# A change to a kernel

A Trainium2 kernel in Tile. Each change is traced through the code before it is run; then its result is given, and at the end why.

## The reference

~~~python
import numpy as np
def setup_inputs():
    batch, n_heads, seq, head_dim = 8, 12, 1024, 64
    return {
        "attn_weights": np.random.randn(batch, n_heads, seq, seq).astype(np.float32),
        "v": np.random.randn(batch, n_heads, seq, head_dim).astype(np.float32),
    }
def reference(attn_weights: np.ndarray, v: np.ndarray) -> np.ndarray:
    return np.einsum('bhqs,bhsd->bhqd', attn_weights, v).astype(np.float32)
import numpy as _np_drawn
_drawn = setup_inputs
def setup_inputs():
    _np_drawn.random.seed(5946337)
    return _drawn()
~~~

## The kernel

This version passes the check below.

~~~python
from contextlib import ExitStack
import concourse.bass as bass
import concourse.tile as tile
from concourse import bass_utils, mybir
from concourse.bass import ds, ts
from concourse._compat import with_exitstack
@with_exitstack
def kernel_body(
    ctx: ExitStack,
    tc: tile.TileContext,
    attn_weights: bass.AP,
    v: bass.AP,
    out: bass.AP,
):
    nc = tc.nc
    fp32 = mybir.dt.float32
    bf16 = mybir.dt.bfloat16
    PE = mybir.EngineType.PE
    B, H, Q, S = attn_weights.shape
    D = v.shape[-1]
    NH = B * H
    P = 128
    VH = 4
    VP = P // VH
    G = Q // VP // 2
    GH = G // 2
    HP = P // 2
    KW = S // (2 * P)
    SB = S // P
    VB = S // VP // SB
    NV = NH // VH
    NU = 2 * NV
    LOOPED = NV - 1
    HELD = 4
    HELD_FROM = LOOPED - HELD
    BY_SYNC = HELD_FROM + 2
    NO = HELD + 2
    pieces_of = {
        NU - 2: [(0, GH), (GH, GH)],
        NU - 1: [(0, 4), (4, 4), (8, 4), (12, 4)],
    }
    attn_q = attn_weights.rearrange("b (hq four) (p r) s -> (b hq) (four p) (r s)", four=VH, p=VP)
    attn_p = attn_weights.rearrange("b (hp two) (p g) s -> (b hp) (two p) (g s)", two=2, p=HP)
    out_q = out.rearrange("b (hq four) (p r) d -> (b hq) (four p) (r d)", four=VH, p=VP)
    out_p = out.rearrange("b (hp two) (p g) d -> (b hp) (two p) g d", two=2, p=HP)
    v_g = v.rearrange("b (hq four) (p r) d -> (b hq) (four p) (r d)", four=VH, p=VP)
    def on_dve(g):
        return g % 8 in (0, 2, 4, 5, 7)
    def count_of(g):
        return sum(on_dve(x) == on_dve(g) for x in range(g + 1))
    PER_DVE = sum(on_dve(g) for g in range(G))
    PER_ACT = G - PER_DVE
    with tc.tile_critical(no_gpsimd_drain=True):
        sem = tc.alloc_semaphore
        sb = lambda name, shape, dt: nc.alloc_sbuf_tensor(name, shape, dt).ap()
        ident = sb("ident", [P, P], fp32)
        spread = sb("spread", [P, VB, P], bf16)
        abf = [sb(f"abf{i}", [P, G, S], bf16) for i in range(2)]
        at = sb("at", [P, G, KW, P, 2], bf16)
        v32 = sb("v32", [P, VB, SB * D], fp32)
        vr = sb("vr", [P, VB, SB * D], bf16)
        vbf = sb("vbf", [P, SB, VH, D], bf16)
        ot = sb("ot", [P, GH, P], fp32)
        osb = [sb(f"osb{i}", [P, 2 * G, D], fp32) for i in range(NO)]
        osb_last = [sb(f"osb_last{i}", [P, G, D], fp32) for i in range(2)]
        bank = [nc.alloc_psum_tensor(f"bank{i}", [P, 512], fp32).ap() for i in range(8)]
        pt = [b.rearrange("p (k j) -> p k j", k=KW) for b in bank[:4]]
        po = bank[4:6]
        px = bank[6:8]
        s_abf = [sem(f"s_abf{i}") for i in range(2)]
        s_piece = {
            (n, k): (s_abf[n % 2], 16 * (n // 2 + 1)) if k == 0 else (sem(f"s_piece{n}_{k}"), 16)
            for n in pieces_of
            for k in range(len(pieces_of[n]))
        }
        s_v0, s_v = sem("s_v0"), sem("s_v")
        s_osb = [sem(f"s_osb{i}") for i in range(NO)]
        s_end = sem("s_end")
        s_t = {True: sem("s_t_dve"), False: sem("s_t_act")}
        s_sp = [sem("s_sp_dve"), sem("s_sp_act")]
        s_m = [sem("s_m_dve"), sem("s_m_act")]
        s_back = sem("s_back")
        s_cp = [sem(f"s_cp{g}") for g in range(G - 4)]
        s_last = [sem("s_last_dve"), sem("s_last_act")]
        s_ot = [sem(f"s_ot{h}") for h in range(2)]
        s_vbf = [sem(f"s_vbf{h}") for h in range(2)]
        s_out, s_fin = sem("s_out"), [sem("s_fin0"), sem("s_fin1")]
        s_memset, s_const, s_vr = sem("s_memset"), sem("s_const"), sem("s_vr")
        pe = nc.tensor
        def transpose_g(a, g, n):
            if g >= 4:
                pe.wait_ge(s_cp[g - 4], n)
            words = a[:, g].bitcast(fp32).rearrange("p (c k) -> p k c", k=KW)
            for k in range(KW):
                last = pe.matmul(
                    out=pt[g % 4][:, k],
                    lhsT=words[:, k],
                    rhs=ident,
                    is_transpose=True,
                    start=(k == 0),
                    stop=(k == KW - 1),
                )
            last.then_inc(s_t[on_dve(g)])
        def spread_v(heads, banks):
            for h, ps in zip(heads, banks):
                rows = ds(h * VP, VP)
                for b in range(VB):
                    last = pe.matmul(
                        out=ps,
                        lhsT=spread[rows, b],
                        rhs=vr[rows, b],
                        start=(b == 0),
                        stop=(b == VB - 1),
                    )
                last.then_inc(s_sp[h % 2])
        def transpose_back():
            for k in range(2):
                for j in range(4):
                    last = pe.matmul(
                        out=px[k][:, ds(j * P, P)],
                        lhsT=ot[:, 4 * k + j],
                        rhs=ident,
                        is_transpose=True,
                        start=(j == 0),
                        stop=(j == 3),
                    )
                last.then_inc(s_back)
        def multiply(outs, h, half, np_, col):
            n = 0
            for kw in range(KW):
                for par in range(2):
                    last = pe.matmul(
                        out=outs,
                        lhsT=vbf[:, 2 * kw + par, h],
                        rhs=at[:, ds(half * GH, GH), kw, ds(col * np_, np_), par],
                        start=(n == 0),
                        stop=(n == SB - 1),
                    )
                    n += 1
            return last
        def wait_both(s, n):
            for x in s:
                pe.wait_ge(x, n)
        def pe_unit(i, n, loaded, it):
            pe.wait_ge(*loaded)
            for g in range(G):
                transpose_g(abf[i], g, n)
            wait_both(s_ot, n)
            if i == 0:
                pe.wait_ge(s_vr, it)
                spread_v(range(VH), po + px)
                wait_both(s_vbf, it * 2)
            transpose_back()
            wait_both(s_last, n)
            for hp in range(2):
                for h in range(2):
                    for half in range(2):
                        outs = po[hp][ds(half * D, D), ds(h * GH * VP, GH * VP)]
                        last = multiply(outs, 2 * hp + h, half, VP, 2 * hp + h)
                last.then_inc(s_m[hp])
        def pair_half(t, half):
            for h in range(2):
                last = multiply(po[h][ds(half * D, D)], 2 * t + h, half, HP, h)
                if half == 1:
                    last.then_inc(s_m[h])
        pe.wait_ge(s_const, 1 + VH)
        with nc.Fori(1, LOOPED + 1, 1, engines=(PE,)) as it:
            loaded = pe.snap(it * 16)
            second = pe.snap(it * 2)
            first = pe.snap(second - 1)
            pe_unit(0, first, (s_abf[0], loaded), it)
            pe_unit(1, second, (s_abf[1], loaded), it)
        for t in range(2):
            n = NU - 2 + t
            starts = {g0: k for k, (g0, gn) in enumerate(pieces_of[n])}
            for g in range(G):
                if g in starts:
                    pe.wait_ge(*s_piece[n, starts[g]])
                if t == 1 and g == 12:
                    wait_both(s_vbf, n + 1)
                    pair_half(t, 0)
                transpose_g(abf[t], g, n + 1)
                if g == (G - 1 if t == 0 else 3):
                    wait_both(s_ot, n + 1)
                    if t == 0:
                        pe.wait_ge(s_vr, NV)
                    spread_v((2 * t, 2 * t + 1), po)
                    transpose_back()
            if t == 0:
                wait_both(s_vbf, n + 1)
            wait_both(s_last, n + 1)
            for half in range(t, 2):
                pair_half(t, half)
        wait_both(s_ot, NU + 1)
        transpose_back()
        def engine(dve):
            eng = nc.vector if dve else nc.scalar
            copy = nc.vector.tensor_copy if dve else nc.scalar.copy
            per = PER_DVE if dve else PER_ACT
            e = 0 if dve else 1
            spreads = 0
            def spread_copy(h, ps):
                nonlocal spreads
                spreads += 1
                eng.wait_ge(s_sp[e], spreads)
                copy(
                    out=vbf[:, :, h], in_=ps.rearrange("p (k d) -> p k d", k=SB)
                ).then_inc(s_vbf[e])
            def back_copy(n, k):
                if n < NU - 2:
                    if n % 2 == 0 and k == 0 and n // 2 >= NO:
                        eng.wait_ge(s_osb[n // 2 % NO], 16 * (n // 2 // NO))
                    rows = osb[n // 2 % NO][:, ds(n % 2 * G, G)]
                else:
                    rows = osb_last[n % 2]
                halves = rows.rearrange("p (half j) d -> p half j d", half=2)
                eng.wait_ge(s_back, 2 * (n + 1) + k + 1)
                return copy(
                    out=halves[:, :, ds(4 * k, 4)].rearrange("p half j d -> p j half d"),
                    in_=px[k].rearrange("p (j half d) -> p j half d", half=2, d=D),
                )
            def middle(n):
                if n < NU - 2:
                    if n % 2 == 0:
                        spread_copy(e, po[e])
                        spread_copy(2 + e, px[e])
                else:
                    spread_copy(2 * (n % 2) + e, po[e])
                if not dve and n > 0:
                    back_copy(n - 1, 0)
                    back_copy(n - 1, 1).then_inc(s_out)
            for n in range(NU):
                for g in range(G):
                    if on_dve(g) == dve:
                        eng.wait_ge(s_t[dve], n * per + count_of(g))
                        ins = copy(
                            out=at[:, g].rearrange("c k j two -> c (k j two)"),
                            in_=bank[g % 4].bitcast(bf16),
                        )
                        if g < G - 4:
                            ins.then_inc(s_cp[g])
                        elif g == (G - 1 if dve else G - 2):
                            ins.then_inc(s_last[e])
                    if g == 3 and n == NU - 1:
                        middle(n)
                if n < NU - 1:
                    middle(n)
                eng.wait_ge(s_m[e], n + 1)
                if n < NU - 2:
                    o = ot.rearrange("c j (h p) -> c h j p", h=VH)[:, ds(2 * e, 2)]
                    x = po[e].rearrange("c (h j p) -> c h j p", h=2, j=GH)
                else:
                    o = ot.rearrange("c j (h p) -> c h j p", h=2)[:, e]
                    x = po[e].rearrange("c (j p) -> c j p", j=GH)
                copy(out=o, in_=x).then_inc(s_ot[e])
            back_copy(NU - 1, 1 - e).then_inc(s_fin[1 - e])
        nc.vector.memset(ident, 0.0).then_inc(s_memset)
        nc.vector.memset(spread, 0.0).then_inc(s_memset)
        for h in range(2):
            nc.vector.memset(ot[:, :, ds(h * HP, HP)], 0.0).then_inc(s_ot[h])
        nc.vector.wait_ge(s_v0, 16)
        nc.vector.tensor_copy(out=vr, in_=v32).then_inc(s_vr)
        engine(True)
        engine(False)
        pool = nc.gpsimd
        def load_attn(n):
            for k, (g0, gn) in enumerate(pieces_of.get(n, [(0, G)])):
                if n < NU - 2:
                    in_ = attn_q[n // 2][:, ds(n % 2 * G * S, G * S)]
                else:
                    in_ = attn_p[n][:, ds(g0 * S, gn * S)]
                pool.dma_start(
                    out=abf[n % 2][:, ds(g0, gn)].rearrange("p g s -> p (g s)"), in_=in_
                ).then_inc(s_abf[n % 2] if k == 0 else s_piece[n, k][0], 16)
        def load_v(iv):
            pool.dma_start(
                out=vr.rearrange("p b x -> p (b x)"), in_=v_g[iv]
            ).then_inc(s_v, 16)
        def store(q, by_sync=False):
            eng = nc.sync if by_sync else pool
            eng.wait_ge(s_out, 2 * q + 2)
            eng.dma_start(
                out=out_q[q],
                in_=osb[q % NO].rearrange("p r d -> p (r d)"),
                **({} if by_sync else {"single_packet": True}),
            ).then_inc(s_end if by_sync else s_osb[q % NO], 16)
        load_attn(0)
        load_attn(1)
        pool.wait_ge(s_memset, 2)
        pool.affine_select(
            out=ident,
            in_=ident,
            compare_op=mybir.AluOpType.not_equal,
            fill=1.0,
            base=0,
            pattern=[[-1, P]],
            channel_multiplier=1,
        ).then_inc(s_const)
        for h in range(VH):
            pool.wait_ge(s_const, h + 1)
            pool.affine_select(
                out=spread[ds(h * VP, VP)],
                in_=spread[ds(h * VP, VP)],
                compare_op=mybir.AluOpType.not_equal,
                fill=1.0,
                base=0,
                pattern=[[1, VB], [-1, P]],
                channel_multiplier=VB,
            ).then_inc(s_const)
        for n in range(NU - 2):
            pool.wait_ge(s_t[True], (n + 1) * PER_DVE)
            load_attn(n + 2)
            if n % 2 == 0:
                q = n // 2
                for s in s_sp:
                    pool.wait_ge(s, 2 * q + 2)
                load_v(q + 1)
                if 0 < q <= HELD_FROM:
                    store(q - 1)
        for q in range(HELD_FROM, BY_SYNC):
            store(q)
        pool.drain()
        nc.sync.dma_start(out=v32.rearrange("p b x -> p (b x)"), in_=v_g[0]).then_inc(s_v0, 16)
        for iv in range(1, NV):
            nc.sync.wait_ge(s_v, 16 * iv)
            nc.sync.sem_inc(s_vr)
        nc.sync.wait_ge(*s_piece[NU - 1, len(pieces_of[NU - 1]) - 1])
        for q in range(BY_SYNC, LOOPED):
            store(q, by_sync=True)
        nc.sync.wait_ge(s_out, NU - 1)
        nc.sync.dma_start(out=out_p[NU - 2], in_=osb_last[0]).then_inc(s_end, 16)
        for k in range(2):
            nc.sync.wait_ge(s_fin[k], 1)
            gs = [x.rearrange("p (half g) d -> p half g d", half=2)[:, :, ds(4 * k, 4)]
                  for x in (out_p[NU - 1], osb_last[1])]
            nc.sync.dma_start(out=gs[0], in_=gs[1]).then_inc(s_end, 16)
        for q in range(BY_SYNC - NO, BY_SYNC):
            nc.sync.wait_ge(s_osb[q % NO], 16 * (q // NO + 1))
        nc.sync.wait_ge(s_end, 16 * (LOOPED - BY_SYNC + 3))
_INS = ['attn_weights', 'v']
_OUTS = [((8, 12, 1024, 64), 'float32')]
def kernel(**inputs):
    import numpy as _np
    import concourse.bacc as _bacc
    import concourse.tile as _tile
    from concourse import mybir as _mybir
    from concourse.bass_utils import run_bass_kernel_spmd as _run
    nc = _bacc.Bacc("TRN2", target_bir_lowering=False, num_devices=1)
    arrays, args = {}, []
    for name in _INS:
        a = _np.ascontiguousarray(inputs[name])
        if a.dtype.kind in "iu":
            a = a.astype(_np.int64)
        arrays[f"in_{name}_dram"] = a
        args.append(nc.dram_tensor(f"in_{name}_dram", a.shape, _mybir.dt.from_np(a.dtype), kind="ExternalInput").ap())
    for i, (shape, dtype) in enumerate(_OUTS):
        dt = _mybir.dt.from_np(_np.dtype(dtype))
        args.append(nc.dram_tensor(f"out_{i}_dram", shape, dt, kind="ExternalOutput").ap())
    with _tile.TileContext(nc) as tc:
        kernel_body(tc, *args)
    r = _run(nc, [arrays], core_ids=[0])
    got = tuple(r.results[0][f"out_{i}_dram"] for i in range(len(_OUTS)))
    return got[0]
~~~

## The check

Each version is built for the chip and then run in the instruction-level simulator with its race detector on. The run must end, and the outputs must be finite and agree with the reference within bounds. A version can fail by a data race, a semaphore race, a deadlock, NaN or inf, wrong values, a read of memory that it has not written, or a refusal by the build. The simulator fills memory that was never written with NaN and refuses most reads of bytes that still belong to an earlier tile. Tile gives a tile its slot at its first write; tiles of one tag take their slots in the order in which the code first writes them, while other ready work may be reordered; a deadlock over slots is found when the kernel is built. The race detector takes semaphore waits and drains, with what follows from them, as order. Queue order serves between TensorE's matmuls and transposes, except in the row-tile case below; on another engine it does not order a compute instruction's write after an earlier compute instruction's read, whatever the distance. It also counts as data races, when nothing orders them, two engines on one PSUM bank and 32-partition quadrant, reads included; two matmuls from different row tiles of one tiling mode into one bank and quadrant; and two Pool instructions in which different Q7 cores both read or both write the same 16 partitions, the cores being counted from each operand's start partition. A wait on an engine's compute instruction covers its earlier compute instructions. Most reads of SBUF or PSUM bytes last written under another tensor's name are refused, padding included.

## Change 1, to the kernel above

~~~diff
--- before.py
+++ after.py
@@ -15,7 +15,7 @@
     nc = tc.nc
     fp32 = mybir.dt.float32
     bf16 = mybir.dt.bfloat16
-    PE = mybir.EngineType.PE
+    PE, DVE, ACT = (getattr(mybir.EngineType, x) for x in ("PE", "DVE", "Activation"))
     B, H, Q, S = attn_weights.shape
     D = v.shape[-1]
     NH = B * H
@@ -34,11 +34,14 @@
     HELD = 4
     HELD_FROM = LOOPED - HELD
     BY_SYNC = HELD_FROM + 2
-    NO = HELD + 2
+    BY_EIGHTS = HELD_FROM // 2
+    NO = 2 + LOOPED - 2 * BY_EIGHTS
     pieces_of = {
         NU - 2: [(0, GH), (GH, GH)],
-        NU - 1: [(0, 4), (4, 4), (8, 4), (12, 4)],
+        NU - 1: [(0, 4), (4, 4), (8, 4), (12, 2), (14, 2)],
     }
+    def slot(q):
+        return q % 2 if q < 2 * BY_EIGHTS else q - 2 * BY_EIGHTS + 2
     attn_q = attn_weights.rearrange("b (hq four) (p r) s -> (b hq) (four p) (r s)", four=VH, p=VP)
     attn_p = attn_weights.rearrange("b (hp two) (p g) s -> (b hp) (two p) (g s)", two=2, p=HP)
     out_q = out.rearrange("b (hq four) (p r) d -> (b hq) (four p) (r d)", four=VH, p=VP)
@@ -86,6 +89,7 @@
         s_vbf = [sem(f"s_vbf{h}") for h in range(2)]
         s_out, s_fin = sem("s_out"), [sem("s_fin0"), sem("s_fin1")]
         s_memset, s_const, s_vr = sem("s_memset"), sem("s_const"), sem("s_vr")
+        s_free = sem("s_free")
         pe = nc.tensor
         def transpose_g(a, g, n):
             if g >= 4:
@@ -113,8 +117,8 @@
                         stop=(b == VB - 1),
                     )
                 last.then_inc(s_sp[h % 2])
-        def transpose_back():
-            for k in range(2):
+        def transpose_back(parts=(0, 1)):
+            for k in parts:
                 for j in range(4):
                     last = pe.matmul(
                         out=px[k][:, ds(j * P, P)],
@@ -125,14 +129,14 @@
                         stop=(j == 3),
                     )
                 last.then_inc(s_back)
-        def multiply(outs, h, half, np_, col):
+        def multiply(outs, h, half, np_, col, j0=0, jn=GH):
             n = 0
             for kw in range(KW):
                 for par in range(2):
                     last = pe.matmul(
                         out=outs,
                         lhsT=vbf[:, 2 * kw + par, h],
-                        rhs=at[:, ds(half * GH, GH), kw, ds(col * np_, np_), par],
+                        rhs=at[:, ds(half * GH + j0, jn), kw, ds(col * np_, np_), par],
                         start=(n == 0),
                         stop=(n == SB - 1),
                     )
@@ -158,11 +162,12 @@
                         outs = po[hp][ds(half * D, D), ds(h * GH * VP, GH * VP)]
                         last = multiply(outs, 2 * hp + h, half, VP, 2 * hp + h)
                 last.then_inc(s_m[hp])
-        def pair_half(t, half):
+        def multiply_pair(t, j0, jn):
             for h in range(2):
-                last = multiply(po[h][ds(half * D, D)], 2 * t + h, half, HP, h)
-                if half == 1:
-                    last.then_inc(s_m[h])
+                for half in range(2):
+                    outs = po[h][ds(half * D, D), ds(j0 * HP, jn * HP)]
+                    last = multiply(outs, 2 * t + h, half, HP, h, j0, jn)
+                last.then_inc(s_m[h])
         pe.wait_ge(s_const, 1 + VH)
         with nc.Fori(1, LOOPED + 1, 1, engines=(PE,)) as it:
             loaded = pe.snap(it * 16)
@@ -174,11 +179,12 @@
             n = NU - 2 + t
             starts = {g0: k for k, (g0, gn) in enumerate(pieces_of[n])}
             for g in range(G):
+                if t == 1 and g == 12:
+                    wait_both(s_vbf, n + 1)
+                    wait_both(s_cp[10:12], n + 1)
+                    multiply_pair(t, 0, 4)
                 if g in starts:
                     pe.wait_ge(*s_piece[n, starts[g]])
-                if t == 1 and g == 12:
-                    wait_both(s_vbf, n + 1)
-                    pair_half(t, 0)
                 transpose_g(abf[t], g, n + 1)
                 if g == (G - 1 if t == 0 else 3):
                     wait_both(s_ot, n + 1)
@@ -188,72 +194,100 @@
                     transpose_back()
             if t == 0:
                 wait_both(s_vbf, n + 1)
-            wait_both(s_last, n + 1)
-            for half in range(t, 2):
-                pair_half(t, half)
+                wait_both(s_last, n + 1)
+                multiply_pair(t, 0, GH)
         wait_both(s_ot, NU + 1)
-        transpose_back()
+        transpose_back((0,))
+        wait_both(s_last, NU)
+        multiply_pair(1, 4, 4)
+        wait_both(s_ot, NU + 2)
+        transpose_back((1,))
         def engine(dve):
             eng = nc.vector if dve else nc.scalar
             copy = nc.vector.tensor_copy if dve else nc.scalar.copy
             per = PER_DVE if dve else PER_ACT
             e = 0 if dve else 1
-            spreads = 0
-            def spread_copy(h, ps):
-                nonlocal spreads
-                spreads += 1
-                eng.wait_ge(s_sp[e], spreads)
+            def spread_copy(h, ps, count):
+                eng.wait_ge(s_sp[e], count)
                 copy(
                     out=vbf[:, :, h], in_=ps.rearrange("p (k d) -> p k d", k=SB)
                 ).then_inc(s_vbf[e])
-            def back_copy(n, k):
+            def back_copy(rows, k, count, half=None):
+                eng.wait_ge(s_back, count)
+                to = rows.rearrange("p (half j) d -> p j half d", half=2)[:, ds(4 * k, 4)]
+                from_ = px[k].rearrange("p (j half d) -> p j half d", half=2, d=D)
+                if half is not None:
+                    to, from_ = to[:, :, half], from_[:, :, half]
+                return copy(out=to, in_=from_)
+            def rows_of(n):
                 if n < NU - 2:
-                    if n % 2 == 0 and k == 0 and n // 2 >= NO:
-                        eng.wait_ge(s_osb[n // 2 % NO], 16 * (n // 2 // NO))
-                    rows = osb[n // 2 % NO][:, ds(n % 2 * G, G)]
-                else:
-                    rows = osb_last[n % 2]
-                halves = rows.rearrange("p (half j) d -> p half j d", half=2)
-                eng.wait_ge(s_back, 2 * (n + 1) + k + 1)
-                return copy(
-                    out=halves[:, :, ds(4 * k, 4)].rearrange("p half j d -> p j half d"),
-                    in_=px[k].rearrange("p (j half d) -> p j half d", half=2, d=D),
+                    return osb[slot(n // 2)][:, ds(n % 2 * G, G)]
+                return osb_last[n % 2]
+            def back_copies(rows, count, free=None):
+                if free is not None:
+                    eng.wait_ge(s_free, free)
+                for k in range(2):
+                    last = back_copy(rows, k, count + k + 1)
+                last.then_inc(s_out)
+            def copy_g(g, count):
+                eng.wait_ge(s_t[dve], count)
+                ins = copy(
+                    out=at[:, g].rearrange("c k j two -> c (k j two)"),
+                    in_=bank[g % 4].bitcast(bf16),
                 )
-            def middle(n):
-                if n < NU - 2:
-                    if n % 2 == 0:
-                        spread_copy(e, po[e])
-                        spread_copy(2 + e, px[e])
-                else:
-                    spread_copy(2 * (n % 2) + e, po[e])
-                if not dve and n > 0:
-                    back_copy(n - 1, 0)
-                    back_copy(n - 1, 1).then_inc(s_out)
-            for n in range(NU):
-                for g in range(G):
-                    if on_dve(g) == dve:
-                        eng.wait_ge(s_t[dve], n * per + count_of(g))
-                        ins = copy(
-                            out=at[:, g].rearrange("c k j two -> c (k j two)"),
-                            in_=bank[g % 4].bitcast(bf16),
-                        )
-                        if g < G - 4:
-                            ins.then_inc(s_cp[g])
-                        elif g == (G - 1 if dve else G - 2):
-                            ins.then_inc(s_last[e])
-                    if g == 3 and n == NU - 1:
-                        middle(n)
-                if n < NU - 1:
-                    middle(n)
-                eng.wait_ge(s_m[e], n + 1)
-                if n < NU - 2:
-                    o = ot.rearrange("c j (h p) -> c h j p", h=VH)[:, ds(2 * e, 2)]
-                    x = po[e].rearrange("c (h j p) -> c h j p", h=2, j=GH)
-                else:
-                    o = ot.rearrange("c j (h p) -> c h j p", h=2)[:, e]
-                    x = po[e].rearrange("c (j p) -> c j p", j=GH)
-                copy(out=o, in_=x).then_inc(s_ot[e])
-            back_copy(NU - 1, 1 - e).then_inc(s_fin[1 - e])
+                if g < G - 4:
+                    ins.then_inc(s_cp[g])
+                elif g == (G - 1 if dve else G - 2):
+                    ins.then_inc(s_last[e])
+            def product_four(count):
+                eng.wait_ge(s_m[e], count)
+                copy(
+                    out=ot.rearrange("c j (h p) -> c h j p", h=VH)[:, ds(2 * e, 2)],
+                    in_=po[e].rearrange("c (h j p) -> c h j p", h=2, j=GH),
+                ).then_inc(s_ot[e])
+            def product_pair(j0, jn, count):
+                eng.wait_ge(s_m[e], count)
+                copy(
+                    out=ot.rearrange("c j (h p) -> c h j p", h=2)[:, e, ds(j0, jn)],
+                    in_=po[e].rearrange("c (j p) -> c j p", j=GH)[:, ds(j0, jn)],
+                ).then_inc(s_ot[e])
+            mine = [g for g in range(G) if on_dve(g) == dve]
+            def unit(n, base, rows, free):
+                of_t, of_sp, of_back, of_m = base
+                for g in mine:
+                    copy_g(g, of_t + (n * per + count_of(g)))
+                if n % 2 == 0:
+                    spread_copy(e, po[e], of_sp + (n + 1))
+                    spread_copy(2 + e, px[e], of_sp + (n + 2))
+                if not dve:
+                    back_copies(rows, of_back + 2 * n, free)
+                product_four(of_m + (n + 1))
+            un, iters = (2, LOOPED) if dve else (4, BY_EIGHTS)
+            with nc.Fori(1, iters + 1, 1, engines=(DVE if dve else ACT,)) as it:
+                base = [eng.snap(it * (un * k) - un * k) for k in (per, 1, 2, 1)]
+                of_free = None if dve else eng.snap(it * 2 - 2)
+                for n in range(un):
+                    rows = osb[(n - 1) // 2 % 2][:, ds((n - 1) % 2 * G, G)]
+                    unit(n, base, rows, of_free + (n + 1) // 2 if n % 2 == 1 and not dve else None)
+            for n in range(un * iters, NU - 2):
+                unit(n, (0, 0, 0, 0), rows_of(n - 1), None)
+            for t in range(2):
+                n = NU - 2 + t
+                for g in mine:
+                    if t == 1 and g >= 12 and mine[mine.index(g) - 1] < 12:
+                        product_pair(0, 4, n + 1)
+                    copy_g(g, n * per + count_of(g))
+                    last = mine[-1] if t == 0 else [x for x in mine if x < 4][-1]
+                    if g == last:
+                        spread_copy(2 * t + e, po[e], n + 1)
+                        if not dve:
+                            back_copies(rows_of(n - 1), 2 * n)
+                if t == 0:
+                    product_pair(0, GH, n + 1)
+            if not dve:
+                back_copy(rows_of(NU - 1), 0, 2 * NU + 1).then_inc(s_fin[0])
+            product_pair(4, 4, NU + 1)
+            back_copy(rows_of(NU - 1), 1, 2 * NU + 2, half=e).then_inc(s_fin[1])
         nc.vector.memset(ident, 0.0).then_inc(s_memset)
         nc.vector.memset(spread, 0.0).then_inc(s_memset)
         for h in range(2):
@@ -278,12 +312,12 @@
             ).then_inc(s_v, 16)
         def store(q, by_sync=False):
             eng = nc.sync if by_sync else pool
-            eng.wait_ge(s_out, 2 * q + 2)
+            eng.wait_ge(s_out, 2 * q + 3)
             eng.dma_start(
                 out=out_q[q],
-                in_=osb[q % NO].rearrange("p r d -> p (r d)"),
+                in_=osb[slot(q)].rearrange("p r d -> p (r d)"),
                 **({} if by_sync else {"single_packet": True}),
-            ).then_inc(s_end if by_sync else s_osb[q % NO], 16)
+            ).then_inc(s_end if by_sync else s_osb[slot(q)], 16)
         load_attn(0)
         load_attn(1)
         pool.wait_ge(s_memset, 2)
@@ -321,21 +355,25 @@
             store(q)
         pool.drain()
         nc.sync.dma_start(out=v32.rearrange("p b x -> p (b x)"), in_=v_g[0]).then_inc(s_v0, 16)
-        for iv in range(1, NV):
-            nc.sync.wait_ge(s_v, 16 * iv)
+        nc.sync.sem_inc(s_free, 2)
+        for q in range(LOOPED):
+            nc.sync.wait_ge(s_v, 16 * (q + 1))
             nc.sync.sem_inc(s_vr)
+            if 0 < q <= 2 * (BY_EIGHTS - 1):
+                nc.sync.wait_ge(s_osb[slot(q - 1)], 16 * ((q - 1) // 2 + 1))
+                nc.sync.sem_inc(s_free)
         nc.sync.wait_ge(*s_piece[NU - 1, len(pieces_of[NU - 1]) - 1])
         for q in range(BY_SYNC, LOOPED):
             store(q, by_sync=True)
-        nc.sync.wait_ge(s_out, NU - 1)
+        nc.sync.wait_ge(s_out, NU)
         nc.sync.dma_start(out=out_p[NU - 2], in_=osb_last[0]).then_inc(s_end, 16)
         for k in range(2):
-            nc.sync.wait_ge(s_fin[k], 1)
+            nc.sync.wait_ge(s_fin[k], k + 1)
             gs = [x.rearrange("p (half g) d -> p half g d", half=2)[:, :, ds(4 * k, 4)]
                   for x in (out_p[NU - 1], osb_last[1])]
             nc.sync.dma_start(out=gs[0], in_=gs[1]).then_inc(s_end, 16)
-        for q in range(BY_SYNC - NO, BY_SYNC):
-            nc.sync.wait_ge(s_osb[q % NO], 16 * (q // NO + 1))
+        for q in range(2 * BY_EIGHTS - 2, BY_SYNC):
+            nc.sync.wait_ge(s_osb[slot(q)], 16 * BY_EIGHTS if q < 2 * BY_EIGHTS else 16)
         nc.sync.wait_ge(s_end, 16 * (LOOPED - BY_SYNC + 3))
 _INS = ['attn_weights', 'v']
 _OUTS = [((8, 12, 1024, 64), 'float32')]
~~~

### Trace

1. The hunks in the diff's order.
- Names `DVE, ACT` as engine types for loops.
- `BY_EIGHTS`, `NO`, `slot(q)` and five pieces for the last unit: `osb` and `s_osb` slots, `s_piece`.
- New semaphore `s_free`.
- `transpose_back(parts)`: `px[0]` and `px[1]` separately, `s_back`.
- `multiply(..., j0, jn)` and `multiply_pair`: column ranges of `po`, group ranges of `at`, `s_m`.
- PE tail: extra waits on `s_cp[10:12]`; the last product is split into 4+4 groups.
- `engine`: register loops on DVE (2 units) and ACT (4 units), a back copy at unit 0, and a new tail.
- `store`: waits 2q+3, `slot(q)`.
- Sync: `s_free` increments, waits on `s_osb`, changed `s_fin` and `s_out` targets.

2. Constants: NV=24, NU=48, LOOPED=23, G=16, GH=8, HELD_FROM=19, BY_SYNC=21, BY_EIGHTS=9, NO=7. `slot` alternates 0,1 for q<18, then gives 2..6 for q=18..22, within 7 buffers. SBUF grows by one `osb`, 32·64·4 = 8192 bytes. The sum is 512+1024+65536+32768+8192+4096+4096+4096+57344+8192 = 185856 bytes per partition, under the 208 KiB that the Trainium skill gives as usable in its SBUF page. Space closes.

3. Loop counts. For `it`, the bases are (it-1)·un·k with k = per, 1, 2, 1. DVE runs 23 trips of 2 units (0..45) and its remainder range is empty. ACT runs 9 trips of 4 (0..35), then units 36..45 with zero bases. At unit n, `s_sp` is awaited at n+1 and n+2 (even n), `s_back` at 2n+1 and 2n+2, `s_m` at n+1. PE gives two `s_sp` per engine per even unit, two `s_back` per unit and one `s_m` per unit. First trip, a middle trip and unit 45 agree. The wait operands are expressions over a snapped value, as legal as `it * 2` in the PE loop.

4. Does the new back copy at unit 0 damage anything? Its rows are `osb[(0-1)//2 % 2]` = `osb[1]`, second half. It reads `px`, which PE has filled by transposing the memset `ot`, so the bytes are zeros. Unit 4 rewrites that half before `store(1)`, which waits `s_out` ≥ 5. The two writes are ordered: ACT's `product_four` increments `s_ot`, PE waits on it, and a later `s_back` returns to ACT. It adds one to `s_out`, which matches 2q+3: `store(0)` waits 3, reached at unit 2's copy of unit 1. The shift closes.

5. Slot reuse. ACT at unit 4i+1 waits `s_free` ≥ 2i+1, at 4i+3 ≥ 2i+2. Sync starts `s_free` at 2 and adds one after each store in order, 0..15. For q=2i the wait needs stores 0..2i-2, the last in slot 0; for q=2i+1 it needs store 2i-1, in slot 1. At i=8 the value 18 needs 16 stores, and q=1..16 supplies 16 increments. Unit 36 writes the second half for q=17 after the wait at unit 35. Reuse closes.

6. Can sync's added waits stall the chain? At q sync waits for `load_v(q+1)`, raises `s_vr`, then waits for store q-1. Pool issues that load before that store in trip n=2q, and the store needs `s_out` = 2q+1, produced in unit 2q. The next `s_vr` is needed only in unit 2q+2, and was raised before the store wait. Store 2i-2 is issued at unit 4i-2, before ACT needs it at 4i+1. No cycle. The end waits for 144 in slots 0 and 1 (nine stores each) and 16 in slots 2..4 match.

7. PE tail, unit 47. At g==12 `s_cp[10]` is DVE's and `s_cp[11]` ACT's; covering earlier copies, they give groups 0..3 and 8..11, exactly what `multiply_pair(1, 0, 4)` reads. `s_vbf` is 48 after both spread copies, so `po` is free. The two halves sit on partitions 0..63 and 64..127. A later `start` on columns 256..511 clears bits over the bank but not data, by the skill's PSUM page, and the first group is complete. No loss.

8. Tail semaphores. `s_ot` starts at 1, reaches 48 after unit 46, 49 after `product_pair(0, 4, 48)` and 50 after `product_pair(4, 4, 49)`. PE waits 49, transposes part 0 (`s_back`=97), waits `s_last`=48, multiplies (`s_m`=49), waits 50, and transposes part 1 (`s_back`=98). DVE reaches the first product copy after g=10, ACT after g=11; PE needs nothing later from them before `multiply_pair`. There is no deadlock. `po` is overwritten only after both readers, by `s_ot` 49.

9. Last back copies. ACT alone does part 0 from `px[0]`, bank 6, while PE writes banks 4 and 5; clean. Then both engines run `back_copy(rows_of(NU - 1), 1, 2 * NU + 2, half=e).then_inc(s_fin[1])`. In it, `from_ = px[k].rearrange("p (j half d) -> p j half d", half=2, d=D)` is indexed `from_[:, :, half]`. Here `half` selects 64 columns of each 128, a free-axis split, not partitions. Does that separate the engines? No: DVE reads columns 0..63 of each j, ACT 64..127, both over all 128 partitions of bank 7.

10. Is there an order between those two reads? Each follows only `eng.wait_ge(s_back, 98)`, satisfied by the same final PE increment. Before it, DVE's and ACT's `product_pair(4, 4, 49)` are both joined by PE, so both engines are released together. After it each only increments `s_fin[1]`, which sync alone awaits. Nothing orders one read against the other. The skill's PSUM page says ScalarE and VectorE reads of one bank and quadrant collide even on disjoint columns, and the check counts that. The replaced line used `1 - e`, so each engine read its own bank.

11. Remaining places. The destinations are disjoint halves of `osb_last[1]`, and sync's wait for `s_fin[1]` ≥ 2 needs both increments. `s_out` ≥ 48 comes from unit 47's back copies. The new pieces (12,2) and (14,2) have matching `s_piece` waits.

12. The loops, slot recycling and split products hold. The deciding fault is the final split of `px[1]` between DVE and ACT: one bank, all four quadrants, two unordered readers on every schedule. The forecast is a PSUM bank conflict reported as a data race.

Verdict before the run: it fails with a data race (chance of passing: 4 in 100).

### Result

The version failed with a data race.

~~~text
PsumBankConflict: PSUM bank conflict (core 0): Activation READ(bank7) and the earlier DVE READ(bank7) both use PSUM bank 7, partitions 0-31, and nothing orders them: the earlier instruction is DVE instruction #583 and engine Activation is only synchronized with DVE instructions through #582.
Prior Instruction I-866 : DVE TensorCopy wait:S[s_back]>=98 out=[dt.float32@osb_last1_set+256:[[1024, 128], [1, 256]]] in=[dt.float32@bank7_set:[[512, 128], [128, 4], [1, 64]]]  update:S[s_fin1]++1
Current Instruction I-1277 : ACT TensorCopy wait:S[s_back]>=98 out=[dt.float32@osb_last1_set+768:[[1024, 128], [1, 256]]] in=[dt.float32@bank7_set+64:[[512, 128], [128, 4], [1, 64]]]  update:S[s_fin1]++1
~~~

## Trying a fix

Steps 9 and 10 found this: DVE I-866 and ACT I-1277 both wait only `s_back` ≥ 98, then read bank7, columns 0 and 64 onward. A repair can give the two readers separate banks; `px[0]` is free by then and keeps the split unserialised.

~~~diff
--- before.py
+++ after.py
@@ -118,14 +118,14 @@
                     )
                 last.then_inc(s_sp[h % 2])
-        def transpose_back(parts=(0, 1)):
+        def transpose_back(parts=(0, 1), split=0):
             for k in parts:
                 for j in range(4):
                     last = pe.matmul(
-                        out=px[k][:, ds(j * P, P)],
+                        out=px[k - split * (j // 2)][:, ds(j * P, P)],
                         lhsT=ot[:, 4 * k + j],
                         rhs=ident,
                         is_transpose=True,
-                        start=(j == 0),
-                        stop=(j == 3),
+                        start=(j in (0, 2 * split)),
+                        stop=(j in (3, 3 - 2 * split)),
                     )
                 last.then_inc(s_back)
@@ -202,5 +202,5 @@
         multiply_pair(1, 4, 4)
         wait_both(s_ot, NU + 2)
-        transpose_back((1,))
+        transpose_back((1,), split=1)
         def engine(dve):
             eng = nc.vector if dve else nc.scalar
@@ -216,7 +216,7 @@
                 eng.wait_ge(s_back, count)
                 to = rows.rearrange("p (half j) d -> p j half d", half=2)[:, ds(4 * k, 4)]
-                from_ = px[k].rearrange("p (j half d) -> p j half d", half=2, d=D)
+                from_ = px[k - (half or 0)].rearrange("p (j half d) -> p j half d", half=2, d=D)
                 if half is not None:
-                    to, from_ = to[:, :, half], from_[:, :, half]
+                    to, from_ = to[:, ds(2 * half, 2)], from_[:, ds(2 * half, 2)]
                 return copy(out=to, in_=from_)
             def rows_of(n):
~~~

DVE now reads j 0 and 1 from bank 7, ACT j 2 and 3 from bank 6, into disjoint parts of `osb_last[1]`. The new risk is PE overwriting bank 6 after ACT's part 0 copy; ACT's later `s_ot` increment, awaited at 50, covers that read. Each bank's first transpose has `start`, and the one `s_back` increment comes last, so counts stay. A race hidden elsewhere is the remaining doubt, and a small one. Chance of passing: 90 in 100.

The patched version passed the check.

The run confirms that the split passes with DVE on bank 7 and ACT on bank 6, and that nothing behind the first message fails; the patched version was not run on a chip. The patch cures the fault without a new wait: `wait_both(s_ot, NU + 2)` already stood before the last transposes. It gives up only the cut by `half`, which becomes a cut by `j`. No other printed place needs mending.

## Why change 1 failed

The deciding rule stands in the check and in the PSUM page of the Trainium skill: two engines on one bank and 32-partition quadrant collide unless they are ordered, reads and disjoint columns included. Before the change `1 - e` gave each engine a bank of its own.

A chip would be harmed where the reads overlap in time: that page measures a ScalarE read with a VectorE read raising `PSUM_COLLISION`, with wrong data. This kernel on a chip: not run.

The trace in hindsight. The forecast was right. Steps 9 and 10 decided it, and the message bears both out. One wording in step 11 is inexact: in the failing version the two destinations are quarters of `osb_last[1]`, one in each half (256 of 1024 elements at `+256` and `+768`); they are disjoint, so its conclusion stands. Recounted: `NO` = 7, SBUF 185856 bytes, `s_ot` 49 and 50, `s_back` 97 and 98, `s_m` 49, `s_free` 18 after 16 increments. The pass of the patched version, which keeps the loops, `s_free` and the 4+4 product split, settles the doubts about those parts in the simulator only.

To carry over. When a PSUM evacuation is split between VectorE and ScalarE, check that the split falls on banks or 32-partition quadrants; a column split of one bank leaves two readers that need an order.
